# A change to a kernel

A Trainium2 kernel in raw Bass. Each change is traced through the code before it is run; then its result is given, and at the end why.

## The inputs

From the reference program:

~~~python
D_MODEL = 1024
BATCH = 1
SEQ = 256
DEPTH = 2
EPS = 1e-6
NEG_INF = -1e30
FORCE_SCORE = 1e9
HEAD_DIM = 64
ATT_SCALE = HEAD_DIM ** -0.5
NSA_HEADS = 8
NSA_KV_GROUPS = 2
NSA_HPG = NSA_HEADS // NSA_KV_GROUPS
CMP_LEN = 32
CMP_STRIDE = 16
CMP_HIDDEN = 2 * HEAD_DIM
SEL_LEN = 64
SEL_TOPN = 16
WINDOW = 512
NSA_QBLOCK = 64
SB_HEADS = 8
SB_QBLOCK = 128
NSA_Q_W = NSA_HEADS * HEAD_DIM
NSA_KV_W = NSA_KV_GROUPS * HEAD_DIM
NSA_GATE_W = 3 * NSA_HEADS
SB_W = SB_HEADS * HEAD_DIM
ATT_SPLIT_W = [NSA_Q_W] + [NSA_KV_W] * 6 + [NSA_GATE_W] + [SB_W] * 3
ATT_IN_W = sum(ATT_SPLIT_W)
ATT_OUT_W = NSA_Q_W + SB_W
HGRN_EXPAND = 128
HGRN_HEADS = D_MODEL // HGRN_EXPAND
HGRN_DK = HGRN_EXPAND
HGRN_W = HGRN_HEADS * HGRN_DK
HGRN_DV = D_MODEL // HGRN_HEADS
HGRN_CHUNK = 64
REC_IN_W = 2 * HGRN_W + 2 * HGRN_HEADS * HGRN_DV
MOE_GROUPS = 4
MOE_EPG = 8
MOE_EXPERTS = MOE_GROUPS * MOE_EPG
MOE_TOPK = 2
MOE_FF = 256
N_ATT = (DEPTH + 1) // 2
N_REC = DEPTH // 2
~~~

The reference program's inputs, by name, type and shape:

~~~text
x: float32 [1, 256, 1024]
norm_mix: float32 [2, 1024]
norm_ffn: float32 [2, 1024]
att_w_in: float32 [1, 1024, 2840]
att_w_out: float32 [1, 1024, 1024]
cmp_pe_k: float32 [1, 32, 64]
cmp_w1_k: float32 [1, 2048, 128]
cmp_w2_k: float32 [1, 128, 64]
cmp_pe_v: float32 [1, 32, 64]
cmp_w1_v: float32 [1, 2048, 128]
cmp_w2_v: float32 [1, 128, 64]
rec_w_in: float32 [1, 1024, 4096]
rec_lb_logits: float32 [2, 1024]
rec_gnorm: float32 [1, 128]
rec_w_out: float32 [1, 1024, 1024]
moe_w_grp: float32 [2, 1024, 4]
moe_b_grp: float32 [2, 4]
moe_w_exp: float32 [2, 1024, 32]
moe_b_exp: float32 [2, 32]
moe_w_gate: float32 [2, 32, 1024, 256]
moe_w_up: float32 [2, 32, 1024, 256]
moe_w_down: float32 [2, 32, 256, 1024]
final_norm: float32 [1024]
~~~

## The kernel

This version passes the check below. Parts that the changes do not touch are left out, as marked.

~~~python
from contextlib import ExitStack
import concourse.bass as bass
from concourse import mybir
F32 = mybir.dt.float32
F32R = mybir.dt.float32r
I32 = mybir.dt.int32
ALU = mybir.AluOpType
ACT = mybir.ActivationFunctionType
AX = mybir.AxisListType
P = 128
T = 256
TT = T // P
D = 1024
KD = D // P
# ... lines 15 to 17 left out
DH = 64
# ... lines 19 to 41 left out
U_Q, U_KV, U_WG, U_CMP, U_QB, U_KB, U_VB, U_WO = range(8)
ATT_UNITS = 9
REC_UNITS = 10
BASE_REC = ATT_UNITS
# ... lines 46 to 67 left out
HIGH_BEFORE = {"q": 0, "kv": 4, "wg": 8, "att": 9, "mix0": 21, "rec": 29, "mix1": 61}
LOW_POOL = {"att": 0, "mix0": 12, "rec": 20, "mix1": 36}
LOW_DVE = {"q": 0, "kv": 4, "wg": 8, "rec": 9}
assert HIGH_BEFORE["mix1"] == 9 + ATT_QUARTERS + MIX_QUARTERS + REC_QUARTERS
READY = {"ident": 1, "eps": 2, "kv2_zero": 3, "later": 4, "rec": 5, "rec_zero": 7}
class Chain:
    def __init__(self, eng, semaphore, base=0):
        self.eng, self.semaphore, self.base, self.n = eng, semaphore, base, 0
    def __call__(self, ins):
        self.n += 1
        ins.then_inc(self.semaphore, 1)
        self.eng.wait_ge(self.semaphore, self.base + self.n)
class Arena:
    def __init__(self, tensor):
        self.tensor, self.at = tensor, 0
    def __call__(self, *shape):
        n = 1
        for s in shape:
            n *= s
        ap = self.tensor[:, self.at:self.at + n]
        self.at += n
        assert self.at <= self.tensor.shape[1], self.at
        if len(shape) == 2:
            return ap.rearrange("p (a b) -> p a b", a=shape[0])
        if len(shape) == 3:
            return ap.rearrange("p (a b c) -> p a b c", a=shape[0], b=shape[1])
        if len(shape) == 4:
            return ap.rearrange("p (a b c d) -> p a b c d", a=shape[0], b=shape[1], c=shape[2])
        return ap
def spread(ap, axis, n):
    a = ap.unsqueeze(axis)
    shape = list(a.shape)
    shape[axis] = n
    return a.broadcast_to(shape)
def hybrid_trunk(nc, x, norm_mix, norm_ffn, att_w_in, att_w_out, cmp_pe_k, cmp_w1_k, cmp_w2_k, cmp_pe_v,
                 cmp_w1_v, cmp_w2_v, rec_w_in, rec_lb_logits, rec_gnorm, rec_w_out, moe_w_grp, moe_b_grp,
                 moe_w_exp, moe_b_exp, moe_w_gate, moe_w_up, moe_w_down, final_norm, out):
    ctx = ExitStack()
    with ctx:
        address = {}
        def sb(name, shape, dt=F32):
            address[name] = (nc.sbuf_base + 31) // 32 * 32
            return ctx.enter_context(nc.sbuf_tensor(name, shape, dt))
        class Signals(dict):
            def __missing__(self, name):
# ... lines 113 to 119 stand in the diff
        xT = sb("xT", [P, KD, T])
        xg_parts = xg[:, :, :].rearrange("p t (k j) -> p t k j", k=KD)
        gain = sb("gain", [P, D])
        ident = sb("ident", [P, P])
        ones = sb("ones", [P, P])
        earlier = sb("earlier", [P, P])
        iota_slot = sb("iota_slot", [P, CAP])
        rank = sb("rank", [P, NE])
        iota_i = sb("iota_i", [P, NE], I32)
        norm_sum = sb("norm_sum", [P, 2 * NL + 1, TT])
        norm_part = sb("norm_part", [P, 2, TT, 4])
        norm_rstd = sb("norm_rstd", [P, 2 * NL + 1, TT])
        eps_col = sb("eps_col", [P, 1])
        w_route = sb("w_route", [P, KD, GR + NE])
        b_route = sb("b_route", [P, GR + NE])
        logit = sb("logit", [P, TT, GR + NE])
        route_t = sb("route_t", [P, 4, TT, NE])
        route_s = sb("route_s", [P, 16, TT])
        chosen = sb("chosen", [P, 2, TT, NE])
        member = sb("member", [P, TT, NE])
        slot_of = sb("slot_of", [P, TT, NE])
        share = sb("share", [P, TT, NE])
        weight = sb("weight", [P, 2, TT])
        passes_f = sb("passes_f", [P, PASS_MAX])
        passes = [sb(f"passes{l}", [1, 1], I32) for l in range(NL)]
        lb_rows = sb("lb_rows", [P, P])[:, :]
        gnorm = sb("gnorm", [P, RV])[:, :]
        arena_t = sb("arena", [P, 19600])
        psum = ctx.enter_context(nc.psum_tensor("psum", [P, 8, 512], F32))
        def bank(b):
            return psum[:, b, :]
        spare = arena_t[:, 0:SPARE * UW].rearrange("p (s w) -> p s w", s=SPARE)
        tail = SPARE * UW
        a = Arena(arena_t)
        qT = a(4, T)
        kv2 = a(2, NSA_G + 1, T)
        ksw = a(2, T)
        vsw = a(TT, 280)
        scores_at = a.at
        scores = a(2, HPG, T)
        probsT = a(2, TT, 512)
        cp = a(TT, NSA_H, 32)
        pcT = a(NSA_G, T)
# ... lines 163 to 236 left out
        mix_hi = rounded("mix_hi", [P, 8, T], "arena", 4 * tail)
        mix_lo = rounded("mix_lo", [P, 8, T], "xT")
# ... lines 239 to 245 left out
        def half_parts(base, m):
            return w_hi[:, m % 2], w_lo[:, RING_SLOT[base + m // 2], :, m % 2 * 256:(m % 2 + 1) * 256]
        def split_low(eng, base, r, stage):
            eng.wait_ge(s["w_high"], HIGH_BEFORE[stage] + r + 1)
            on_dve = stage == "kv" or stage == "rec" and r % 2 == 0
            eng.tensor_tensor(quarter_lo(base, r), quarter(base, r), quarter_hi(r).bitcast(F32), ALU.subtract)\
                .then_inc(s["w_low_dve" if on_dve else "w_low_pool"], 1)
# ... lines 253 to 269 left out
        def load(sp, dst, parts, arrived):
            for i, (part, src) in enumerate(parts):
                sp.dma_start(part(dst), src).then_inc(arrived if i < 2 else s["cmp_w1_rest"], 16)
# ... lines 273 to 278 left out
        def down_slots(l, last=False):
# ... lines 280 to 301 left out
        def load_down(sp, l, q, last=False):
# ... lines 303 to 308 left out
        def _(sp):
# ... lines 310 to 334 left out
            for l in range(NL):
                if l:
                    for i, parts in enumerate(plan_rec):
                        if i < 2:
                            sp.wait_ge(s["gate_up0"], NQ * more + NQ - 1)
                        elif i < FIRST_REC:
                            sp.wait_ge(s["down0"], NQ * more + NQ)
                        load_ring(sp, BASE_REC + i, parts)
                first = list(first_units(l))
                def load_first(c):
                    sp.wait_ge(s["unit_used"], FIRST_NEEDED[l][c])
                    load(sp, gate_up_slots(l, 0)[c], first[c], s[f"first_loaded{c}"])
# ... lines 347 to 396 left out
        def _(pool):
# ... lines 398 to 424 left out
            for dst, fill in ((cmask, NEG), (cvis, 0.0)):
                link(pool.affine_select(out=dst[:, :, :], in_=dst[:, :, :], compare_op=ALU.is_ge, fill=fill,
# ... lines 427 to 438 left out
            link(pool.tensor_scalar(iota_slot[:, :], rank[:, 0:CAP], 1.0, None, ALU.add))
# ... lines 440 to 449 left out
            for r in range(MIX_QUARTERS):
                split_low(pool, U_WO, r, "mix0")
# ... lines 452 to 487 left out
            pool.wait_ge(s["w_low_pool"], LOW_POOL["mix1"])
# ... lines 489 to 506 left out
        def _(act):
            link = Chain(act, s["act_chain"])
            def norm(v, t, buf):
# ... lines 510 to 512 left out
                else:
                    act.wait_ge(s["h_done"], H_NEEDED[v][t])
# ... lines 515 to 525 left out
            def split_mix(l, r):
                if r == 0:
                    act.wait_ge(*((s["rec_psum"], REC_QUARTERS) if l else (s["proj_psum"], 12)))
                if r >= 4:
                    act.wait_ge(s["mix_psum"], 8 * l + r // 2 * 2 - 2)
                split_high(BASE_REC + 8 if l else U_WO, r)
            def mix_and_norm(l):
                v = 2 * l + 1
                for m in range(4):
                    for r in (2 * m + 4, 2 * m + 5):
                        if r < MIX_QUARTERS:
                            split_mix(l, r)
                    for t in range(TT):
                        act.wait_ge(s["h_done"], 12 * l + 2 * m + t + 1)
# ... lines 540 to 566 left out
            def proj(n):
# ... lines 568 to 572 left out
                elif n == 2:
                    last = None
                    for kv in range(2):
                        for g in range(NSA_G):
                            part = bank(0)[g * DH:(g + 1) * DH, kv * T:(kv + 1) * T]
                            act.activation(kv2[0:DH, kv, g, :], part, ACT.Copy).then_inc(s["kv2_done"], 1)
                            last = act.activation(kv2[DH:P, kv, g, 0:T - 1], part[:, 1:T], ACT.Copy)
# ... lines 580 to 582 left out
                elif n == 4:
                    act.activation(vsw[:, 0, :], src[:, 0:280], ACT.Copy).then_inc(s["proj_even"], 1)
                elif n == 6:
                    act.activation(qbT[:, 0:2, :], src.rearrange("p (a t) -> p a t", a=2), ACT.Copy,
                                   scale=DH ** -0.5).then_inc(s["proj_even"], 1)
                elif n == 8:
                    act.activation(kbT[:, 0:2, :], src.rearrange("p (a t) -> p a t", a=2), ACT.Copy)\
                        .then_inc(s["proj_even"], 1)
                elif n == 10:
# ... lines 592 to 616 left out
            act.activation(vc4, bank(5)[:, 64:192].rearrange("p (g d) -> p g d", g=2), ACT.Copy)\
                .then_inc(s["cmp_kv_done"], 1)
            act.wait_ge(s["proj_even"], 3)
            act.wait_ge(s["proj_odd"], 3)
            act.activation(gates, vsw[:, :, C_GATE - C_KW:280], ACT.Exp, scale=-1.0)\
                .then_inc(s["gate_exp"], 1)
            for r in range(4):
                if r % 2 == 0:
                    act.wait_ge(s["proj_psum"], 3 + r // 2)
                split_high(U_QB, r)
            act.wait_ge(s["cmp_shifted"], 1)
            act.activation(cs, cs, ACT.Exp).then_inc(s["cmp_probs"], 1)
            def exps(u):
                nk = P * (u // 4 + 1)
                act.wait_ge(s["nsa_max"], u + 1)
                for i in range(HPG):
                    v = scores[:, u % 2, i, 0:nk]
                    act.activation(v, v, ACT.Exp, bias=stat[:, u % 2, 0, i:i + 1],
                                   accum_out=stat[:, u % 2, 1, i:i + 1]).then_inc(s["nsa_exp"], 1)
            def exp_ln(hd):
                act.wait_ge(s["sb_abs"], hd + 1)
                v = ztmp[:, hd % 2, :]
                link(act.activation(v, v, ACT.Exp))
                act.activation(v, v, ACT.Ln, bias=1.0).then_inc(s["sb_ln"], 1)
            exps(0)
            for u in range(8):
                if u + 1 < 8:
                    exps(u + 1)
                else:
                    exp_ln(0)
                n = PROJ_AT.get(u)
                if n in (6, 8, 10):
                    proj(n)
                if n in (6, 7, 8, 9):
                    act.wait_ge(s["proj_psum"], n + 1)
                    for r in (2 * n - 8, 2 * n - 7):
                        split_high(U_QB, r)
                if u == 0:
                    act.wait_ge(s["cmp_pT"], 1)
                    act.activation(pcT, bank(3).rearrange("p (g t) -> p g t", g=2), ACT.Copy)\
                        .then_inc(s["cmp_pT_done"], 1)
                act.wait_ge(s["nsa_pT"], u + 1)
# ... lines 659 to 664 stand in the diff
                               ACT.Copy).then_inc(s["oT_high"], 1)
            exp_ln(1)
# ... lines 667 to 674 stand in the diff
                act.activation(za[:, hd % 3, :], bank(SB_BANKS[hd])[:, 0:384], ACT.Exp).then_inc(s["sb_a"], 1)
            def route(l):
                act.wait_ge(s["route_diff"], l + 1)
                for t in range(TT):
                    act.activation(route_t[:, 3, t, 0:GR], logit[:, t, 0:GR], ACT.Exp,
                                   bias=route_s[:, 0, t:t + 1], accum_out=route_s[:, 1, t:t + 1])\
                        .then_inc(s["route_exp"], 1)
                act.activation(route_s[:, 5, :], route_s[:, 4, :], ACT.Exp).then_inc(s["route_exp"], 1)
            def gathered(l, n):
                act.wait_ge(s[f"gathered{l}"], 2 * n + 1)
                act.activation(gatheredT[:, 0:4, :], bank(0).rearrange("p (k c) -> p k c", k=4), ACT.Copy)\
                    .then_inc(s[f"gatheredT{l}"], 1)
            def silu(l, n):
                act.wait_ge(s[f"gate_up{l}"], n + 1)
                act.activation(egate, bank(3)[:, 0:FF], ACT.Exp, scale=-1.0).then_inc(s[f"egate{l}"], 1)
                act.wait_ge(s[f"egate{l}"], 3 * n + 1)
                act.activation(egate, egate, ACT.Ln, bias=1.0).then_inc(s[f"egate{l}"], 1)
                act.wait_ge(s[f"egate{l}"], 3 * n + 2)
                act.activation(egate, egate, ACT.Exp, scale=-1.0).then_inc(s[f"egate{l}"], 1)
            def turned(l, n):
                act.wait_ge(s[f"hid_psum{l}"], n + 1)
                act.activation(hidT, bank(4)[:, 0:FF].rearrange("p (j c) -> p j c", j=KF), ACT.Copy)\
                    .then_inc(s[f"hidT{l}"], 1)
                act.activation(shareT, bank(4)[:, FF:2 * FF].rearrange("p (t c) -> p t c", t=TT), ACT.Copy)\
                    .then_inc(s[f"shareT{l}"], 1)
            def rows(l, n):
                act.wait_ge(s[f"down{l}"], n + 1)
                act.activation(y_rows[:, 0:512], bank(5), ACT.Copy).then_inc(s[f"y_rows{l}"], 1)
            def body(l, n):
                gathered(l, n)
                turned(l, n - 1)
                silu(l, n)
                rows(l, n - 1)
            def experts(l):
                route(l)
                gathered(l, 0)
                silu(l, 0)
                body(l, 1)
                with act.Fori(1, NQ // 2) as i:
                    body(l, 2 * i)
                    body(l, 2 * i + 1)
                turned(l, NQ - 1)
# ... lines 717 to 730 left out
            def split_rec(r):
                if r == 0:
                    act.wait_ge(s["down0"], NQ * more + NQ)
                elif r >= 4:
# ... lines 735 to 753 left out
            def decay_exps(hh, first):
                sl = slice(4 * hh, 4 * hh + 4)
                if first:
# ... lines 757 to 804 left out
            for r in range(4):
                split_mix(1, r)
# ... lines 807 to 819 left out
            for b in range(4):
                act.wait_ge(s["recT_psum"], b + 1)
                act.activation(mix_hi[:, 4 * (b % 2):4 * (b % 2) + 4, (b // 2) * P:(b // 2 + 1) * P],
# ... lines 823 to 828 left out
        def _(dve):
            link = Chain(dve, s["dve_chain"])
            def norm(v, t):
# ... lines 832 to 836 left out
                rows, dst, g = h[:, t, :], xg[:, t, :], gain[:, :]
                if v < 2 * NL:
                    rows = rows.rearrange("p (j k) -> p j k", k=KD)
                    dst = xg_parts[:, t].rearrange("p k j -> p j k")
                    g = g.rearrange("p (j k) -> p j k", k=KD)
                dve.scalar_tensor_tensor(out=dst, in0=rows, scalar=norm_rstd[:, v, t:t + 1],
# ... lines 843 to 867 left out
            def proj(n):
                dve.wait_ge(s["proj_psum"], n + 1)
                src = bank(n % 2)
                pair = src.rearrange("p (a t) -> p a t", a=2)
                if n in (1, 7):
                    dst = (qT if n == 1 else qbT)[:, 2:4, :]
                    ins = dve.tensor_scalar(dst, pair, DH ** -0.5, None, ALU.mult)
                elif n == 3:
                    ins = dve.tensor_copy(ksw, pair)
                elif n == 5:
                    ins = dve.tensor_copy(vsw[:, 1, :], src[:, 0:280])
                elif n == 9:
                    ins = dve.tensor_copy(kbT[:, 2:4, :], pair)
# ... lines 881 to 897 left out
            for kv in range(2):
                link(dve.tensor_scalar(cmp_x[:, kv, :], hidden[:, kv, 0:NSA_G * NC],
                                       cmp_bias[:, kv:kv + 1], None, ALU.add))
            link(dve.tensor_tensor(cmp_g, cmp_x, cmp_x, ALU.mult))
            link(dve.tensor_scalar(cmp_g, cmp_g, GELU_B, 1.0, ALU.mult, ALU.add))
            dve.tensor_tensor(cmp_g, cmp_g, cmp_x, ALU.mult).then_inc(s["cmp_inner"], 1)
            dve.wait_ge(s["cmp_exp"], 1)
            link(dve.tensor_scalar(cmp_g, cmp_g, 1.0, None, ALU.add))
# ... lines 906 to 914 left out
            link(dve.tensor_scalar(gates, gates, 1.0, None, ALU.add))
            link(dve.reciprocal(gates, gates))
            dve.wait_ge(s["cmp_scores"], 1)
            for t in range(TT):
                for g in range(NSA_G):
                    c = t * HPG * NC
                    link(dve.tensor_tensor(cs[:, t, g * HPG:(g + 1) * HPG], bank(4 + g)[:, c:c + HPG * NC]
                                           .rearrange("p (h c) -> p h c", h=HPG),
                                           spread(cmask[:, t, :], 1, HPG), ALU.add))
# ... lines 924 to 927 left out
            def mask(u):
# ... lines 929 to 936 left out
                dve.tensor_tensor(v.rearrange("p (g j) k -> p g j k", g=NSA_G), src, m, ALU.add)\
# ... lines 938 to 952 left out
            def sb_abs(hd):
                dve.wait_ge(s["sb_z"], hd + 1)
                if hd >= 3:
                    dve.wait_ge(s["sb_e"], hd - 2)
                z, r = bank(SB_BANKS[hd])[:, 0:384], zt[:, hd % 3, :]
                link(dve.tensor_scalar(r, z, 0.0, None, ALU.max))
                dve.scalar_tensor_tensor(out=ztmp[:, hd % 2, :], in0=r, scalar=-2.0, in1=z,
                                         op0=ALU.mult, op1=ALU.add).then_inc(s["sb_abs"], 1)
            mask(0)
            dve.wait_ge(s["cmp_probs"], 1)
            link(dve.tensor_reduce(cstat[:, 1, :], flat, AX.X, ALU.add))
# ... lines 964 to 966 left out
                                   gates[:, :, 0:NSA_H], ALU.mult))
            link(dve.tensor_tensor(flat, flat, spread(cstat[:, 3, :], 2, NC), ALU.mult))
            for t in range(TT):
                dve.tensor_tensor(cp[:, t, :, 0:NC], cs[:, t], spread(cvis[:, t, :], 1, NSA_H), ALU.mult)\
                    .then_inc(s["cmp_p_done"], 1)
            for u in range(8):
                if u + 1 < 8:
                    mask(u + 1)
                scale(u)
                if PROJ_AT.get(u) in (7, 9, 11):
                    proj(PROJ_AT[u])
                if u == 7:
                    sb_abs(0)
                    sb_abs(1)
                if u >= 4:
                    dve.wait_ge(s["nsa_pT"], u + 1)
                    if u >= 6:
                        dve.wait_ge(s["nsa_pv"], u - 1)
                    dve.tensor_copy(probsT[:, u % 2, 1, :], bank(3)).then_inc(s["nsa_pT_odd"], 1)
            def out_low(a, b):
                dve.tensor_tensor(mix_lo[:, a:a + 2, :], bank(b).rearrange("p (a t) -> p a t", a=2),
                                  mix_hi[:, a:a + 2, :].bitcast(F32), ALU.subtract).then_inc(s["oT_low"], 1)
            def sb_out(b):
                dve.wait_ge(s["sb_pv"], 4 * b + 4)
                link(dve.tensor_copy(mix_hi[:, 4 + 2 * b:6 + 2 * b, :], bank(2 + b).rearrange("p (a t) -> p a t", a=2)))
                out_low(4 + 2 * b, 2 + b)
            for hd in range(SB_H):
                dve.wait_ge(s["sb_ln"], hd + 1)
                dve.tensor_tensor(zt[:, hd % 3, :], zt[:, hd % 3, :], ztmp[:, hd % 2, :], ALU.add)\
                    .then_inc(s["sb_t"], 1)
                if hd == 0:
                    for g in range(NSA_G):
                        dve.wait_ge(s["oT_high"], g + 1)
                        dve.wait_ge(s["proj_psum"], 12)
                        out_low(2 * g, 6 + g)
                if hd + 2 < SB_H:
                    sb_abs(hd + 2)
                if hd == 6:
                    sb_out(0)
            sb_out(1)
            def add_mix(l, banks):
                v = 2 * l + 1
# ... lines 1009 to 1017 stand in the diff
                for t in range(TT):
                    xT_half(v, t)
            def route(l):
                dve.wait_ge(s["route_psum"], l + 1)
                dve.wait_ge(s["route_loaded"], 64 * (l + 1))
                for t in range(TT):
                    ins = dve.tensor_tensor(logit[:, t, :], bank(4 + t)[:, 0:GR + NE], b_route[:, :], ALU.add)
                    ins.then_inc(s["route_logit"], 1)
                dve.wait_ge(s["route_logit"], TT * (l + 1))
                lg, le = logit[:, :, 0:GR], logit[:, :, GR:]
                t0, t1 = route_t[:, 0], route_t[:, 1]
                link(dve.tensor_reduce(route_s[:, 0, :], lg, AX.X, ALU.max, negate=True))
                link(dve.tensor_tensor(t0[:, :, 0:GR], lg, spread(route_s[:, 0, :], 2, GR), ALU.add))
                link(dve.scalar_tensor_tensor(out=t0[:, :, 0:GR], in0=t0[:, :, 0:GR], scalar=0.0,
                                              in1=spread(rank[:, 0:GR], 1, TT), op0=ALU.is_lt, op1=ALU.add))
                link(dve.tensor_reduce(route_s[:, 2, :], t0[:, :, 0:GR], AX.X, ALU.min))
                link(dve.tensor_tensor(t1[:, :, 0:GR], spread(rank[:, 0:GR], 1, TT),
                                       spread(route_s[:, 2, :], 2, GR), ALU.not_equal))
                for t in range(TT):
                    link(dve.scalar_tensor_tensor(out=t0[:, t, :].rearrange("p (g e) -> p g e", g=GR),
                                                  in0=spread(t1[:, t, 0:GR], 2, EPG), scalar=NEG,
                                                  in1=le[:, t, :].rearrange("p (g e) -> p g e", g=GR),
                                                  op0=ALU.mult, op1=ALU.add))
                for k in range(2):
                    link(dve.tensor_reduce(route_s[:, 6 + k, :], t0, AX.X, ALU.max))
                    link(dve.tensor_tensor(t1, t0, spread(route_s[:, 6 + k, :], 2, NE), ALU.is_lt))
                    link(dve.tensor_tensor(t1, t1, spread(rank[:, :], 1, TT), ALU.add))
                    link(dve.tensor_reduce(route_s[:, 3, :], t1, AX.X, ALU.min))
                    link(dve.tensor_tensor(chosen[:, k], spread(rank[:, :], 1, TT),
                                           spread(route_s[:, 3, :], 2, NE), ALU.is_equal))
                    if k == 0:
                        link(dve.scalar_tensor_tensor(out=t0, in0=chosen[:, 0], scalar=3.0 * NEG, in1=t0,
                                                      op0=ALU.mult, op1=ALU.add))
                dve.tensor_tensor(route_s[:, 4, :], route_s[:, 7, :], route_s[:, 6, :], ALU.subtract)\
                    .then_inc(s["route_diff"], 1)
                dve.tensor_tensor(member[:, :, :], chosen[:, 0], chosen[:, 1], ALU.add)\
                    .then_inc(s["member_done"], 1)
                dve.wait_ge(s["route_exp"], 3 * (l + 1))
                link(dve.tensor_scalar(route_s[:, 10, :], route_s[:, 5, :], 1.0, None, ALU.add))
                link(dve.tensor_tensor(route_s[:, 11, :], route_s[:, 10, :], route_s[:, 1, :], ALU.mult))
                link(dve.reciprocal(weight[:, 0, :], route_s[:, 11, :]))
                link(dve.tensor_tensor(weight[:, 1, :], weight[:, 0, :], route_s[:, 5, :], ALU.mult))
                dve.wait_ge(s["slot_psum"], l + 1)
                dve.wait_ge(s["member_done"], l + 1)
                link(dve.scalar_tensor_tensor(out=slot_of[:, :, :],
                                              in0=bank(6)[:, 0:TT * NE].rearrange("p (t e) -> p t e", t=TT),
                                              scalar=1.0, in1=member[:, :, :], op0=ALU.add, op1=ALU.mult))
            def shares_and_rounds(l):
                link(dve.tensor_tensor(route_t[:, 1], chosen[:, 0], spread(weight[:, 0, :], 2, NE), ALU.mult))
                link(dve.tensor_tensor(share[:, :, :], chosen[:, 1], spread(weight[:, 1, :], 2, NE), ALU.mult))
                link(dve.tensor_tensor(share[:, :, :], share[:, :, :], route_t[:, 1], ALU.add))
# ... lines 1069 to 1073 left out
                link(dve.tensor_reduce(route_s[:, 9, 0:1], passes_f[:, 0:PASS_MAX - 1], AX.X, ALU.add))
# ... lines 1075 to 1079 left out
            def add_rows(l, m, done):
                dve.wait_ge(s[f"added{l}"], 4 * m + 4)
                for i, b in enumerate(COMBINE_BANKS):
# ... lines 1083 to 1085 left out
                    dve.tensor_tensor(v, bank(b), v, ALU.add).then_inc(done, 1)
# ... lines 1087 to 1111 left out
            def experts(l):
# ... lines 1113 to 1132 left out
                with dve.If(more > 0):
                    with dve.Fori(0, more) as r:
                        dve.tensor_scalar(slot_of[:, :, :], slot_of[:, :, :], -float(CAP), None, ALU.add)\
# ... lines 1136 to 1144 left out
                add_rows(l, NQ * more + NQ - 1, s["h_done"])
# ... lines 1146 to 1162 left out
            link(dve.tensor_tensor(lbt[:, 2, :], lbt[:, 0, :], lbt[:, 1, :], ALU.add))
            link(dve.reciprocal(lbt[:, 3, :], lbt[:, 2, :]))
            link(dve.tensor_tensor(lbt[:, 0, :], lbt[:, 0, :], lbt[:, 3, :], ALU.mult))
            def key(m):
                v = rA[:, 2 * m:2 * m + 2, :]
                dve.wait_ge(s["rec_f"], m + 1)
                link(dve.tensor_scalar(v, v, 1.0, None, ALU.add))
# ... lines 1170 to 1172 left out
            def cumulate(hh):
# ... lines 1174 to 1176 left out
                dve.tensor_tensor_scan(flat_cum, reset, rC[:, sl, :].rearrange("p h t -> p (h t)"), 0.0,
                                       ALU.mult, ALU.add).then_inc(s["rec_cum"], 1)
# ... lines 1179 to 1200 left out
            for m in range(16):
# ... lines 1202 to 1205 left out
                elif m < 8:
# ... lines 1207 to 1220 left out
            for c in range(NCH - 1):
# ... lines 1222 to 1225 left out
                else:
                    for hd in range(RH):
                        d = slice(hd * RV, (hd + 1) * RV)
                        dve.scalar_tensor_tensor(out=states[c][:, d], in0=states[c - 1][:, d],
                                                 scalar=decay[:, hd, c:c + 1], in1=kv[:, d],
                                                 op0=ALU.mult, op1=ALU.add).then_inc(s["state_done"], 1)
# ... lines 1232 to 1242 left out
            for b in range(4):
                dve.wait_ge(s["recT_high"], b + 1)
                part = (slice(None), slice(4 * (b % 2), 4 * (b % 2) + 4), slice(b // 2 * P, (b // 2 + 1) * P))
                dve.tensor_tensor(mix_lo[part], bank(b).rearrange("p (k t) -> p k t", k=4),
                                  mix_hi[part].bitcast(F32), ALU.subtract).then_inc(s["recT_low"], 1)
# ... lines 1248 to 1250 left out
        def _(pe):
# ... lines 1252 to 1272 left out
            def tile_T(dst, lhs):
                for k in range(KD):
                    last = pe.matmul(dst, lhs(k), xT[:, k, :], start=(k == 0), stop=(k == KD - 1))
                return last
            def tile_rows(dst, t, rhs):
                for k in range(KD):
                    last = pe.matmul(dst, xT[:, k, t * P:(t + 1) * P], rhs(k), start=(k == 0), stop=(k == KD - 1))
                return last
            def three(dst, ready, a_hi, a_lo, b_hi, b_lo, a_first):
                for k in range(KD):
                    pe.matmul(dst, a_hi(k), b_hi(k), start=(k == 0), stop=False)
                    if a_first:
                        pe.matmul(dst, a_hi(k), b_lo(k), start=False, stop=False)
                    else:
                        pe.matmul(dst, a_lo(k), b_hi(k), start=False, stop=False)
                if ready is not None:
                    pe.wait_ge(*ready)
                for k in range(KD):
                    if a_first:
                        last = pe.matmul(dst, a_lo(k), b_hi(k), start=False, stop=(k == KD - 1))
                    else:
                        last = pe.matmul(dst, a_hi(k), b_lo(k), start=False, stop=(k == KD - 1))
                return last
            def proj(n):
# ... lines 1297 to 1307 left out
                elif n in (4, 5):
# ... lines 1309 to 1312 left out
                elif n in (6, 7, 8, 9):
                    for i in range(2):
                        r = 2 * (n - 6) + i
                        pe.wait_ge(s["w_low_pool"], LOW_POOL["att"] + r + 1)
# ... lines 1317 to 1319 left out
                else:
                    pe.wait_ge(s["w_low_pool"], LOW_POOL["att"] + 2 * (n - 6) + 2)
                    high, low = half_parts(U_QB, n - 6)
                    for t in range(TT):
                        last = three(b[:, t * 256:(t + 1) * 256], None, lambda k: x_hi[:, k, t * P:(t + 1) * P],
                                     lambda k: x_lo[:, t, k, :], lambda k: high[:, k, :],
                                     lambda k: low[:, k, :], True)
                last.then_inc(s["proj_psum"], 1)
            def free_units(k):
                pe.drain().then_inc(s["unit_used"], k)
# ... lines 1330 to 1332 left out
            free_units(1)
# ... lines 1334 to 1339 left out
            free_units(1)
# ... lines 1341 to 1361 left out
            free_units(2)
# ... lines 1363 to 1371 left out
                        last = pe.matmul(bank(4 + g)[:, c:c + NC], q_of(g * HPG + i, t), kcT[g * DH:(g + 1) * DH, :],
                                         start=True, stop=True)
            last.then_inc(s["cmp_scores"], 1)
            def nsa_scores(u):
                t, br, half, nk = u // 4, u // 2 % 2, u % 2, P * (u // 4 + 1)
                if u == 0:
                    pe.wait_ge(s["cmp_shifted"], 1)
                    pe.wait_ge(s["proj_odd"], 2)
                else:
                    pe.wait_ge(s["nsa_masked"], u)
                for j in range(2):
                    for g in range(NSA_G):
                        last = pe.matmul(bank(4 + g)[:, j * nk:(j + 1) * nk], q_of(g * HPG + 2 * half + j, t),
                                         ksw[g * DH:(g + 1) * DH, br, 0:nk], start=True, stop=True)
                last.then_inc(s["nsa_scores"], 1)
            def nsa_T(u):
                pe.wait_ge(s["nsa_scaled"], u + 1)
                if u >= 1:
                    pe.wait_ge(s["nsa_pT_even"], u)
                if u >= 5:
                    pe.wait_ge(s["nsa_pT_odd"], u - 4)
                for kb in range(u // 4 + 1):
                    for i in range(HPG):
                        last = pe.transpose(bank(2 + kb)[:, i * P:(i + 1) * P],
                                            scores[:, u % 2, i, kb * P:(kb + 1) * P], ident[:, :])
                last.then_inc(s["nsa_pT"], 1)
            def nsa_pv(u):
                t, br, half = u // 4, u // 2 % 2, u % 2
                pe.wait_ge(s["nsa_pT_even"], u + 1)
                if u >= 4:
                    pe.wait_ge(s["nsa_pT_odd"], u - 3)
                for kb in range(t + 1):
                    for g in range(NSA_G):
                        acc = bank(6 + g).rearrange("p (a t) -> p a t", a=2)
                        for par in range(2):
                            i = 2 * g + par
                            last = pe.matmul(acc[par * DH:(par + 1) * DH, half, t * P:(t + 1) * P],
                                             vsw[:, kb, br * P + g * DH:br * P + (g + 1) * DH],
                                             probsT[:, u % 2, kb, i * P:(i + 1) * P],
                                             start=False, stop=True, skip_group_check=True)
                last.then_inc(s["nsa_pv"], 1)
            def sb_z(pair):
                if pair == 0:
# ... lines 1415 to 1424 stand in the diff
                              start=True, stop=True, skip_group_check=True)
                for hd in (2 * pair, 2 * pair + 1):
                    p0 = hd % 2 * DH
                    pe.matmul(bank(SB_BANKS[hd])[:, T:T + P], kbT[p0:p0 + DH, pair, P:T], qbT[p0:p0 + DH, pair, P:T],
                              start=False, stop=True, skip_group_check=True).then_inc(s["sb_z_raw"], 1)
                for hd in (2 * pair, 2 * pair + 1):
                    pe.wait_ge(s["sb_z_raw"], hd + 1)
                    pe.matmul(bank(SB_BANKS[hd]).rearrange("p (a n) -> p a n", a=2)[:, :, 0:P], ident_r[:, :],
                              spread(before_r[:, :], 1, 2), start=False, stop=True, skip_group_check=True)\
                        .then_inc(s["sb_z"], 1)
            def sb_e(hd):
                pe.wait_ge(s["sb_t"], hd + 1)
                z, t = bank(SB_BANKS[hd]), zt[:, hd % 3, :]
                pe.matmul(z[:, 0:T], later_own, t[:, 0:T], start=False, stop=True, skip_group_check=True)
                pe.matmul(z[:, P:T], later_all, t[:, T:T + P], start=False, stop=True, skip_group_check=True)
                pe.matmul(z[:, T:T + P], later_own, t[:, T:T + P], start=False, stop=True, skip_group_check=True)\
                    .then_inc(s["sb_e"], 1)
            def sb_pv(pair):
                pe.wait_ge(s["sb_a"], 2 * pair + 2)
                acc = bank(2 + pair // 2)[:, pair % 2 * T:(pair % 2 + 1) * T]
                for kb in range(2):
                    for hd in (2 * pair, 2 * pair + 1):
                        p0, p = hd % 2 * DH, za[:, hd % 3, :]
                        out_t, of = (acc[p0:p0 + DH, P:T], p[:, T:T + P]) if kb else (acc[p0:p0 + DH, :], p[:, 0:T])
                        last = pe.matmul(out_t, vb[:, kb, hd * DH:(hd + 1) * DH], of, start=(kb == 0 and pair % 2 == 0),
                                         stop=True, skip_group_check=True)
                last.then_inc(s["sb_pv"], 2)
            nsa_scores(0)
            for u in range(8):
                if u + 1 < 8:
                    nsa_scores(u + 1)
                if u == 1:
                    pe.wait_ge(s["cmp_pT_done"], 1)
                    for i in range(HPG):
                        for g in range(NSA_G):
                            last = pe.matmul(bank(6 + g)[i % 2 * DH:(i % 2 + 1) * DH, i // 2 * T:(i // 2 + 1) * T],
                                             vc4[i * 32:(i + 1) * 32, g, :], pcT[i * 32:(i + 1) * 32, g, :],
                                             start=(i < 2), stop=True, skip_group_check=True)
                        if i % 2:
                            last.then_inc(s["cmp_pv"], 1)
                            pe.wait_ge(s["cmp_pv"], i // 2 + 1)
                if u >= 1:
                    nsa_pv(u - 1)
                if u in PROJ_AT:
                    proj(PROJ_AT[u])
                    if PROJ_AT[u] in (7, 9, 11):
                        free_units(1)
                if u == 0:
                    pe.wait_ge(s["cmp_p_done"], 2)
                    for g in range(NSA_G):
                        for t in range(TT):
                            last = pe.transpose(bank(3)[:, g * T + t * P:g * T + (t + 1) * P],
                                                cp[:, t, g * HPG:(g + 1) * HPG, :].rearrange("p h c -> p (h c)"),
                                                ident[:, :])
                    last.then_inc(s["cmp_pT"], 1)
                if u == 7:
                    sb_z(0)
# ... lines 1482 to 1511 stand in the diff
                              lambda j: high[:, j, :], lambda j: low[:, j, :], True).then_inc(s["mix_psum"], 1)
                    if m % 2:
# ... lines 1514 to 1521 stand in the diff
                pe.wait_ge(s["route_loaded"], 64 * (l + 1))
                for t in range(TT):
                    pe.wait_ge(s["xT_front"], TT * (2 * l + 1) + t + 1)
                    pe.wait_ge(s["xT_back"], TT * (2 * l + 1) + t + 1)
                    last = tile_rows(bank(4 + t)[:, 0:GR + NE], t, lambda k: w_route[:, k, :])
                last.then_inc(s["route_psum"], 1)
                keep_clock(ROUTE, 3)
                pe.wait_ge(s["member_done"], l + 1)
                both = member[:, :, :].rearrange("p t e -> p (t e)")
                pe.matmul(bank(6)[:, 0:2 * NE], earlier[:, :], both, start=True, stop=True, skip_group_check=True)
                pe.matmul(bank(6)[:, NE:2 * NE], ones[:, :], member[:, 0, :], start=False, stop=True,
                          skip_group_check=True).then_inc(s["slot_psum"], 1)
                pe.matmul(bank(7)[:, 0:NE], ones[:, :], member[:, 0, :], start=True, stop=False)
                pe.matmul(bank(7)[:, 0:NE], ones[:, :], member[:, 1, :], start=False, stop=True)\
                    .then_inc(s["total_psum"], 1)
            def combine(l, m, gathers=None):
                pe.wait_ge(s[f"shareT{l}"], m + 1)
                pe.wait_ge(s[f"y_rows{l}"], 2 * m + 2)
                for i, b in enumerate(COMBINE_BANKS):
                    t, half = divmod(i, 2)
                    if i == 2 and gathers is not None:
                        pe.wait_ge(s[f"gatheredT{l}"], 2 * gathers + 2)
                    pe.matmul(bank(b), shareT[:, t, :], y_rows[:, half * 512:(half + 1) * 512],
                              start=True, stop=True).then_inc(s[f"combined{l}"], 1)
            def gather(l, n):
                pe.wait_ge(s[f"slots{l}"], n + 1)
                for k in range(KD):
                    for t in range(TT):
                        last = pe.matmul(bank(k // 4)[:, k % 4 * P:(k % 4 + 1) * P], xg_parts[:, t, k, :],
                                         slots[:, t].rearrange("p e c -> p (e c)"), start=(t == 0), stop=(t == TT - 1))
                    if k % 4 == 3:
                        last.then_inc(s[f"gathered{l}"], 1)
            def gate_up(l, n, e, k, w):
                return pe.matmul(bank(3)[e * CAP:(e + 1) * CAP, :].rearrange("p (w f) -> p w f", w=2),
                                 gatheredT[:, k, e * CAP:(e + 1) * CAP], w, start=(k == 0), stop=(k == KD - 1))
            def first_gate_up(l):
                pe.wait_ge(s[f"gatheredT{l}"], 2)
                for c in range(KD // 2):
                    pe.wait_ge(s[f"first_loaded{c}"], 32 * (l + 1))
                    w = gate_up_slots(l, 0)[c].rearrange("p (w e r f) -> p w e r f", w=2, e=QE, r=2)
                    for r in range(2):
                        for e in range(QE):
# ... lines 1564 to 1651 left out
            for m in range(8):
# ... lines 1653 to 1655 left out
                for i in range(2):
                    r = 2 * m + i
                    if i:
                        pe.wait_ge(s["w_low_pool"], LOW_POOL["rec"] + m + 1)
# ... lines 1660 to 1664 left out
                if m % 2:
                    free_units(1)
            for m in range(8, 16):
# ... lines 1668 to 1672 left out
                pe.wait_ge(s["w_low_pool"], LOW_POOL["rec"] + m + 1)
                high, low = half_parts(BASE_REC, m)
                for t in range(TT):
                    three(bank(4 + m % 4)[:, t * 256:(t + 1) * 256], None,
                          lambda k: x_hi[:, k, t * P:(t + 1) * P], lambda k: x_lo[:, t, k, :],
                          lambda k: high[:, k, :], lambda k: low[:, k, :], True).then_inc(s["rec_psum"], 1)
                if m % 2:
                    free_units(1)
# ... lines 1681 to 1714 left out
            for t in range(TT):
                pe.wait_ge(s["rec_a_masked"], 4)
                acc = psum[:, 4 + 2 * t:6 + 2 * t, :].rearrange("p b n -> p (b n)")
                for hd in range(RH):
                    d = slice(hd * P, (hd + 1) * P)
                    pe.matmul(acc[:, d], aMv[:, t * RH + hd, :], rv[:, t, d], start=(hd % 4 == 0), stop=True,
                              skip_group_check=True)
                for c in (2 * t, 2 * t + 1):
                    if c == 0:
                        continue
                    pe.wait_ge(s["state_done"], RH * c)
                    for hd in range(RH):
                        d = slice(hd * P, (hd + 1) * P)
                        last = pe.matmul(acc[c % 2 * CH:(c % 2 + 1) * CH, d], r3[:, hd, c * CH:(c + 1) * CH],
                                         states[c - 1][:, d], start=False, stop=True, skip_group_check=True)
# ... lines 1730 to 1758 left out
~~~

## The check

Each version is built for the chip and then run in the instruction-level simulator with its race detector on. The run must end, and the outputs must be finite and agree with the reference within bounds. A version can fail by a data race, a semaphore race, a deadlock, NaN or inf, wrong values, a read of memory that it has not written, or a refusal by the build. The simulator fills memory that was never written with NaN and refuses most reads of bytes that still belong to an earlier tile.

## Change 1, to the kernel above

~~~diff
--- before.py
+++ after.py
@@ -113,7 +113,7 @@
                 self[name] = ctx.enter_context(nc.semaphore(name))
                 return self[name]
         s = Signals()
-        SB_BANKS = (4, 5, 0, 1, 6, 7, 4, 5)
+        SB_BANKS = (4, 5, 0, 1, 4, 5, 0, 1)
         ring = sb("ring", [P, NU, UW])
         h = sb("h", [P, TT, D])
         xg = sb("xg", [P, TT, D])
@@ -659,6 +659,8 @@
                 if u >= 2:
                     act.wait_ge(s["nsa_pv"], u - 1)
                 act.activation(probsT[:, u % 2, 0, :], bank(2), ACT.Copy).then_inc(s["nsa_pT_even"], 1)
+            for r in (0, 1):
+                split_mix(0, r)
             act.wait_ge(s["nsa_pv"], 8)
             for g in range(NSA_G):
                 act.activation(mix_hi[:, 2 * g:2 * g + 2, :], bank(6 + g).rearrange("p (a t) -> p a t", a=2),
@@ -667,8 +669,8 @@
             for hd in range(SB_H):
                 if hd + 2 < SB_H:
                     exp_ln(hd + 2)
-                if hd < 4:
-                    split_mix(0, hd)
+                if hd in (1, 3):
+                    split_mix(0, 2 + hd // 2)
                 act.wait_ge(s["sb_e"], hd + 1)
                 if hd >= 3:
                     act.wait_ge(s["sb_pv"], (hd - 3) // 2 * 2 + 2)
@@ -1009,9 +1011,10 @@
                 for m in range(4):
                     for t in range(TT):
                         c = slice(m * 256, (m + 1) * 256)
-                        dve.wait_ge(s["mix_psum"], 8 * l + 2 * m + t + 1)
-                        dve.tensor_tensor(h[:, t, c], bank(banks[m % 2 * 2 + t])[:, 0:256],
-                                          h[:, t, c], ALU.add).then_inc(s["h_done"], 1)
+                        apart = l or m >= 2
+                        dve.wait_ge(s["mix_psum"], 8 * l + 2 * m + (t if apart else 1) + 1)
+                        part = bank(banks[m % 2 * 2 + t])[:, 0:256] if apart else bank(6 + m)[:, t * 256:(t + 1) * 256]
+                        dve.tensor_tensor(h[:, t, c], part, h[:, t, c], ALU.add).then_inc(s["h_done"], 1)
                         if m == 3 and t == 0:
                             norm(v, 0)
                 norm(v, 1)
@@ -1415,10 +1418,8 @@
                     pe.wait_ge(s["nsa_masked"], 8)
                     pe.wait_ge(s["proj_odd"], 6)
                     pe.wait_ge(s["proj_even"], 6)
-                elif pair == 2:
-                    pe.wait_ge(s["oT_low"], 2)
-                elif pair == 3:
-                    pe.wait_ge(s["sb_a"], 2)
+                elif pair >= 2:
+                    pe.wait_ge(s["sb_a"], 2 * pair - 2)
                 for hd in (2 * pair, 2 * pair + 1):
                     p0 = hd % 2 * DH
                     pe.matmul(bank(SB_BANKS[hd])[:, 0:T], kbT[p0:p0 + DH, pair, 0:P], qbT[p0:p0 + DH, pair, :],
@@ -1482,30 +1483,55 @@
                     sb_z(1)
                 nsa_T(u)
             nsa_pv(7)
+            def mix_part(m, t, heads):
+                pe.wait_ge(s["w_low_pool"], LOW_POOL["mix0"] + 2 * m + 2)
+                if m == 0 and t == 0:
+                    pe.wait_ge(s["oT_high"], 2)
+                    pe.wait_ge(s["oT_low"], 2 if heads[0] == 0 else 4)
+                high, low = half_parts(U_WO, m)
+                dst = bank(6 + m)[:, t * 256:(t + 1) * 256]
+                for j in heads:
+                    own, rest = (v[:, j, t * P:(t + 1) * P] for v in (mix_hi, mix_lo))
+                    first = heads[0] == 0 and j == 0
+                    pe.matmul(dst, own, high[:, j, :], start=first, stop=False, skip_group_check=True)
+                    pe.matmul(dst, own, low[:, j, :], start=False, stop=False, skip_group_check=True)
+                    last = pe.matmul(dst, rest, high[:, j, :], start=False, stop=(j == KD - 1), skip_group_check=True)
+                return last
+            front, back = range(KD // 2), range(KD // 2, KD)
             pe.wait_ge(s["nsa_pT_even"], 8)
             pe.wait_ge(s["nsa_pT_odd"], 4)
             sb_e(0)
             sb_e(1)
-            sb_z(2)
             sb_e(2)
             sb_e(3)
+            sb_z(2)
             sb_pv(0)
+            mix_part(0, 0, front)
             sb_z(3)
             sb_e(4)
             sb_e(5)
             sb_pv(1)
+            mix_part(0, 1, front)
             sb_e(6)
+            mix_part(1, 0, front)
             sb_e(7)
             sb_pv(2)
+            mix_part(1, 1, front)
             sb_pv(3)
             def mix(l, base, banks, tile_ready=None):
                 for m in range(4):
+                    if l == 0 and m < 2:
+                        for t in range(TT):
+                            mix_part(m, t, back).then_inc(s["mix_psum"], 1)
+                        if m % 2:
+                            free_units(1)
+                        continue
                     pe.wait_ge(s["w_low_pool"], LOW_POOL[f"mix{l}"] + 2 * m + 2)
                     high, low = half_parts(base, m)
                     for t in range(TT):
                         if m == 0 and tile_ready:
                             tile_ready(t)
-                        if m >= 2:
+                        if l and m >= 2:
                             pe.wait_ge(s["h_done"], 12 * l + 2 * (m - 2) + t + 1)
                         three(bank(banks[m % 2 * 2 + t])[:, 0:256], None,
                               lambda j: mix_hi[:, j, t * P:(t + 1) * P], lambda j: mix_lo[:, j, t * P:(t + 1) * P],
@@ -1514,8 +1540,6 @@
                         free_units(1)
                 for t in range(TT):
                     transposes(2 * l + 1, t)
-            pe.wait_ge(s["oT_high"], 2)
-            pe.wait_ge(s["oT_low"], 4)
             pe.wait_ge(s["sb_a"], SB_H)
             mix(0, U_WO, (0, 1, 4, 5))
             def route(l):
~~~

### Trace

1. The diff, hunk by hunk.
- `SB_BANKS`: heads 4 and 5 move from banks 6, 7 to 4, 5; heads 6 and 7 move from 4, 5 to 0, 1.
- ACT: `split_mix(0, 0)` and `split_mix(0, 1)` go before `wait_ge(s["nsa_pv"], 8)`; splits 2 and 3 go to hd 1 and 3.
- DVE `add_mix`: for l = 0 and m < 2 it reads bank 6 + m, columns t*256 onward, after `mix_psum` 2m + 2.
- PE `sb_z`: pairs 2 and 3 wait on `sb_a` 2 and 4, instead of `oT_low` 2 and `sb_a` 2.
- PE order: `sb_z(2)` moves from before `sb_e(2)` to after `sb_e(3)`; `mix_part` is new, with front calls placed among the `sb_e` and `sb_pv` calls.
- PE `mix`: back halves for l = 0, m < 2; the `h_done` wait now needs `l`.
- PE: the waits `oT_high` 2 and `oT_low` 4 before `mix(0, ...)` are removed.

2. Bank reuse by heads 4 and 5. Does `sb_z(2)` overwrite banks 4 and 5 while ACT still reads them? ACT reads head hd's bank in the `ACT.Exp` that increments `sb_a`. `sb_z(2)` waits for `sb_a` 2*2 - 2 = 2, so the exponentials of heads 0 and 1 are complete. DVE read those banks earlier in `sb_abs`, whose result feeds ACT's `exp_ln`, then `sb_t`, `sb_e` and `sb_a`. For pair 3, `sb_a` 4 covers heads 2 and 3 in banks 0 and 1. Both reuses are ordered by the new wait.

3. The moved ACT splits. `split_mix(0, 0)` waits for `proj_psum` 12. Can PE reach that count without ACT going further? The projections in `PROJ_AT` are issued within PE's loop over u, and ACT has finished its own loop over u by this point. The last PE steps of that loop, `sb_z(1)` and `nsa_T(7)`, use increments from before the moved splits. Splits 2 and 3 have no wait of their own, since r is neither 0 nor at least 4. The order 0, 1, 2, 3 is kept, so `w_high` still counts in quarter order.

4. The first heads on the three queues. `sb_z(0)` and `sb_z(1)` run before `nsa_T(7)`; each increments `sb_z` once per head, so `sb_z` is 4 afterwards. DVE runs `sb_abs(0)` and `sb_abs(1)` at u == 7, and ACT runs `exp_ln(0)` and `exp_ln(1)`.
- DVE hd = 0: `sb_ln` 1 arrives, `sb_t` becomes 1, the two `out_low` calls follow, then `sb_abs(2)` waits for `sb_z` 3, which is met.
- PE `sb_e(0)` waits for `sb_t` 1 and makes `sb_e` 1.
- DVE hd = 1: `sb_t` becomes 2; `sb_abs(3)` waits for `sb_z` 4 and `sb_e` 1, both met.
- PE `sb_e(1)` waits for `sb_t` 2 and makes `sb_e` 2. ACT can then bring `sb_a` to 2.

5. The middle trip, where the order changed. Who supplies `sb_z` 5, and does PE reach it? DVE hd = 2 waits for `sb_ln` 3, which ACT gives through `exp_ln(2)` at its hd = 0, and makes `sb_t` 3. It then runs `if hd + 2 < SB_H: sb_abs(hd + 2)`, which is `sb_abs(4)`. The first line there is `dve.wait_ge(s["sb_z"], hd + 1)`, so it needs 5, and `sb_z` stands at 4.
The fifth increment belongs to `sb_z(2)`. The new PE order is `sb_e(0)`, `sb_e(1)`, `sb_e(2)`, `sb_e(3)`, `sb_z(2)`. `sb_e(2)` waits for `sb_t` 3 and passes. `sb_e(3)` waits for `sb_t` 4.

6. Can `sb_t` reach 4 by another route? The increment printed for it is the `tensor_tensor` at the top of DVE's hd loop, once per head, and the fourth belongs to hd = 3. DVE reaches hd = 3 only after passing `sb_abs(4)`. Thus DVE waits for `sb_z` 5 from PE's `sb_z(2)`, while PE waits in `sb_e(3)` for `sb_t` 4 from DVE's hd = 3. Each is program-ordered behind the other's missing increment. The Trainium skill describes VectorE's queue as strict FIFO and TensorE's matmuls as starting and completing in program order; its LDWEIGHTS pull-ahead does not run a later `wait_ge` or matmul past a blocked one. The cycle depends on no timing.

7. Does the old order show the same wait pair as safe? There `sb_z(2)` stood before `sb_e(2)`. It needed `oT_low` 2, which DVE gives at hd = 0, so `sb_z` 5 and 6 existed before PE asked for `sb_t` 3. The new `sb_a` 2 wait would itself be satisfiable; the position after `sb_e(3)` is what closes the loop.

8. The second pair, for comparison. `sb_abs(6)` runs at DVE hd = 4, after `sb_t` 5. PE's `sb_z(3)` precedes `sb_e(4)` and needs `sb_a` 4. ACT's heads 2 and 3 need `sb_e` 3 and 4, and head 3 also needs `sb_pv` 2, which `sb_pv(0)` supplies earlier. That place has no cycle of its own.

9. `mix_part` accumulation in banks 6 and 7. `dst` is `bank(6 + m)[:, t * 256:(t + 1) * 256]`, so t = 0 and t = 1 share one 2 KiB bank and all four quadrants. `first` is true at j = 0 for both t values. Does the second start damage the first group? `mix_part(0, 0, front)` leaves a partial sum in columns 0 to 255 with its bits set. `mix_part(0, 1, front)` then starts with `start=True`. By the Trainium skill's PSUM page, that clears the bits of the whole bank over the written quadrants. When `mix_part(0, 0, back)` arrives with `start=False`, its first matmul overwrites the front sum instead of adding. The same holds for m = 1 in bank 7. This would lose heads 0 to 3 for t = 0 in both column parts, a finite error, if the run came that far.

10. The other waits. The front parts wait for `oT_high` 2 and `oT_low` 2 before touching banks 6 and 7, so ACT's and DVE's reads of those banks are complete. The back part of m = 0, t = 0 waits for `oT_low` 4, which replaces the removed wait. For m = 2 and 3, `banks[m % 2 * 2 + t]` gives banks 0, 1, 4, 5, which hold no earlier mix sum, and `sb_a` 8 covers the attention readers. In `add_mix`, `mix_psum` 2 and 4 cover the whole of banks 6 and 7 before DVE reads either, so no bank conflict appears there.

11. Weighing. Two faults stand. The cleared partial sums of step 9 would show as wrong values only after the back halves run. The circular wait of steps 5 and 6 comes earlier, at `sb_e(3)`, before any `mix_part`, and holds on every schedule. The forecast is that the simulator stops with DVE waiting on `sb_z` and PE waiting on `sb_t`.

Verdict before the run: it deadlocks (chance of passing: 2 in 100).

### Result

The version deadlocked.

~~~text
DeadlockException: Deadlock detected!
simulate(): machine quiescent with 51 timeline(s) still parked — deadlock:
  core 0 I-1013: parked on SemWait { wait: SyncWait { sync_type: semaphore, id: 171, ant_name: Some("sb_abs"), wait_mode: sem_ge_imm, wait_value: Some(5), wait_reg: None }, receive_overhead_ns: 8 }
  core 0 I-104: parked on SemWait { wait: SyncWait { sync_type: semaphore, id: 113, ant_name: Some("sb_pv"), wait_mode: sem_ge_imm, wait_value: Some(8), wait_reg: None }, receive_overhead_ns: 0 }
  core 0 I-1889: parked on SemWait { wait: SyncWait { sync_type: semaphore, id: 225, ant_name: Some("sb_z"), wait_mode: sem_ge_imm, wait_value: Some(5), wait_reg: None }, receive_overhead_ns: 11 }
  core 0 I-3838: parked on SemWait { wait: SyncWait { sync_type: semaphore, id: 226, ant_name: Some("sb_t"), wait_mode: sem_ge_imm, wait_value: Some(4), wait_reg: None }, receive_overhead_ns: 29 }
[cut]
~~~

## Why change 1 failed

Another version passed the same check. Against the failing version:

~~~diff
--- before.py
+++ after.py
@@ -1492,7 +1492,7 @@
                 dst = bank(6 + m)[:, t * 256:(t + 1) * 256]
                 for j in heads:
                     own, rest = (v[:, j, t * P:(t + 1) * P] for v in (mix_hi, mix_lo))
-                    first = heads[0] == 0 and j == 0
+                    first = heads[0] == 0 and j == 0 and t == 0
                     pe.matmul(dst, own, high[:, j, :], start=first, stop=False, skip_group_check=True)
                     pe.matmul(dst, own, low[:, j, :], start=False, stop=False, skip_group_check=True)
                     last = pe.matmul(dst, rest, high[:, j, :], start=False, stop=(j == KD - 1), skip_group_check=True)
@@ -1503,17 +1503,17 @@
             sb_e(0)
             sb_e(1)
             sb_e(2)
+            mix_part(0, 0, front)
+            sb_z(2)
             sb_e(3)
-            sb_z(2)
             sb_pv(0)
-            mix_part(0, 0, front)
+            mix_part(0, 1, front)
+            sb_e(4)
             sb_z(3)
-            sb_e(4)
             sb_e(5)
             sb_pv(1)
-            mix_part(0, 1, front)
+            mix_part(1, 0, front)
             sb_e(6)
-            mix_part(1, 0, front)
             sb_e(7)
             sb_pv(2)
             mix_part(1, 1, front)
~~~

The rule comes from the code: each queue meets its waits in the order written. DVE at hd = 2 makes `sb_t` 3, then `if hd + 2 < SB_H: sb_abs(hd + 2)` runs `sb_abs(4)`, whose `dve.wait_ge(s["sb_z"], hd + 1)` needs 5. `sb_z(0)` and `sb_z(1)` give 4 in all; the fifth comes from `sb_z(2)`. The changed PE order is `sb_e(2)`, `sb_e(3)`, `sb_z(2)`, and `sb_e(3)` waits for `sb_t` 4, which DVE gives only at hd = 3. The message shows both ends: I-1889 on `sb_z` 5 and I-3838 on `sb_t` 4. I-1013, on `sb_abs` 5, is ACT's `exp_ln(4)`, a consequence; I-104, on `sb_pv` 8, is likely another.

The same `sb_abs` and `sb_e` lines stand in the passing kernel, where `sb_z(2)` came before `sb_e(2)`.

The repair puts `sb_z(2)` before `sb_e(3)`. Its wait `sb_a` 2 needs only `sb_e` 2, so this cures the cycle. `sb_e(4)` may then precede `sb_z(3)`, since `sb_t` 5 needs only `sb_z` 6, while `sb_e(5)` stays behind `sb_z(3)`.

A chip would hang too (not run): the Trainium skill's page on debugging hangs lists unsatisfiable semaphore waits as a cause.

The trace in hindsight. The forecast was right. Step 5 decided it, and step 6 closed the other source of `sb_t` 4; the message prints both values.

Step 9 is false in "lose heads 0 to 3": j runs over `range(KD // 2)`, four slices of 128 rows at `HEAD_DIM` 64, so all eight NSA heads would be lost for t = 0.

The rest of step 9, the second `start` clearing the bits of the bank, follows the Trainium skill's PSUM page. That fault was not reached in this run. The passing version does not have it, because `first` now also requires `t == 0`.

Step 3 rested on left-out lines: the values of `PROJ_AT` are not printed. The result shows that ACT got past it.

To carry over. When a producer call such as `sb_z(2)` is moved later on its queue, list the waits it now stands behind and check, head by head, that none needs an increment issued after a wait on that producer.
